# A change to a kernel

A Trainium2 kernel in raw Bass. Each change is traced through the code before it is run; then its result is given, and at the end why.

## The inputs

From the reference program:

~~~python
D_MODEL = 1024
BATCH = 1
SEQ = 1024
DEPTH = 2
N_EVEN = (DEPTH + 1) // 2
N_ODD = DEPTH // 2
DN_ALPHA = (2.0 * DEPTH) ** 0.25
DN_BETA = (8.0 * DEPTH) ** -0.25
RNN_WIDTH = D_MODEL // 2
RNN_HEADS = 8
RNN_HEAD_DIM = RNN_WIDTH // RNN_HEADS
CONV_WIDTH = 4
RG_C = 8.0
MLA_HEADS = 8
MLA_NOPE = 64
MLA_ROPE = 32
MLA_V = 64
MLA_Q_RANK = D_MODEL // 4
MLA_KV_RANK = D_MODEL // 8
MLA_WIDTH = MLA_HEADS * MLA_V
ROPE_THETA = 10000.0
Q_BLOCK = 128
AB_WIDTH = RNN_WIDTH + MLA_WIDTH
AB_IN = RNN_WIDTH + AB_WIDTH + MLA_Q_RANK + MLA_KV_RANK + MLA_ROPE
SSD_INNER = 2 * D_MODEL
SSD_HEAD_DIM = 64
SSD_HEADS = SSD_INNER // SSD_HEAD_DIM
SSD_GROUPS = 4
SSD_STATE = 128
SSD_CHUNK = 128
SSD_CONV_DIM = SSD_INNER + 2 * SSD_GROUPS * SSD_STATE
SSD_IN = SSD_INNER + SSD_CONV_DIM + SSD_HEADS
DEPTH_2 = 1
MIX_WIDTH = D_MODEL
ATTN_WIDTH = MIX_WIDTH // 2
SSM_WIDTH = MIX_WIDTH - ATTN_WIDTH
HEAD_DIM = 64
N_HEADS = ATTN_WIDTH // HEAD_DIM
BLOCK = 128
SSM_GROUP = 16
D_FF = 2816
def setup_inputs(seed=0):
    out = dict(first_inputs(seed))
    for name, value in second_inputs(seed + 1).items():
        if name != "x":
            out[name + "_2"] = value
    return out
def setup_inputs(seed=0):
    import zlib
    import numpy as np
    out = dict(_drawn_inputs(seed))
    spreads = {}
    factors = {'ab_conv_b': 2.693,
     'ab_gate_a_b': 8.0,
     'ab_gate_x_b': 8.0,
     'mla_q_norm': 8.0,
     'mla_kv_norm': 8.0,
     'ssd_conv_b': 4.148,
     'a_re_2': 200.0,
     'b_glu_2': 23.167,
     'ffn2_post_g_2': 3.542,
     'a_im_2': 33.296,
     'log_dt_2': 37.944,
     'b_re_2': 45.32,
     'b_im_2': 46.936,
     'c_re_2': 45.472,
     'c_im_2': 46.256}
    for name, (base, spread) in spreads.items():
        noise = np.random.default_rng([zlib.crc32(name.encode()), seed]).standard_normal(out[name].shape)
        drawn = base * np.exp(spread * noise) if base else spread * noise
        out[name] = __import__('jax').numpy.asarray(drawn.astype(out[name].dtype))
    for name, factor in factors.items():
        out[name] = (out[name] * factor).astype(out[name].dtype)
    return out
~~~

## The kernel

This version passes the check below. Parts that the changes do not touch are left out, as marked.

~~~python
import math
from contextlib import ExitStack
import numpy as np
import concourse.bass as bass
from concourse import mybir
F32 = mybir.dt.float32
F32R = mybir.dt.float32r
I32 = mybir.dt.int32
ALU = mybir.AluOpType
ACT = mybir.ActivationFunctionType
P = 128
SEQ = 1024
D = 1024
KT = D // P
TT = SEQ // P
HALF = 512
RNN = 512
MLA_HEADS, NOPE, ROPE = 8, 64, 32
Q_RANK, KV_RANK = 256, 128
AB_IN = RNN + 1024 + Q_RANK + KV_RANK + ROPE
MLA_SCALE = (NOPE + ROPE) ** -0.5
DN_ALPHA = 4.0 ** 0.25
# ... lines 23 to 35 left out
B_IN = 0
# ... lines 37 to 43 left out
    order = [(0, "in", j) for j in range(SSD_AHEAD)]
# ... lines 45 to 64 left out
    at = 0
# ... lines 66 to 75 left out
        self.eng, self.sem, self.n, self.i, self.per = eng, sem, 0, None, 0
# ... lines 77 to 80 left out
    def wait(self, mark=None):
        k = self.n if mark is None else mark
        self.eng.wait_ge(self.sem, k if self.i is None else k + self.i * self.per)
    def link(self, ins):
        self(ins)
        self.wait()
# ... lines 87 to 95 left out
def _build(nc, ctx, ins, out):
    sems = {}
    def sem(name):
        if name not in sems:
            sems[name] = ctx.enter_context(nc.semaphore(name))
        return sems[name]
    base = 16512
    def at(name, kib, shape, dt=F32):
        return nc.alloc_sbuf_tensor_at(name, shape, dt, offset=base + int(kib * 1024))
# ... lines 105 to 113 left out
    SM = at("SM", 28.25, [P, 320])
# ... lines 115 to 117 left out
    ACC = at("ACC", 32, [P, KT, SEQ])
# ... lines 119 to 122 left out
    T = [at(f"T{k}", 192 + 4 * k, [P, SEQ]) for k in range(3)]
    DTT = at("DTT", 204, [P, TT, SSD_HEADS])
    ADT = at("ADT", 205, [P, TT, SSD_HEADS])
    ECS = at("ECS", 206, [P, TT, SSD_HEADS])
# ... lines 127 to 138 stand in the diff
    SEL = at("SEL", 124, [16, TT, P])
# ... lines 140 to 142 left out
    WUQ = at("WUQ", 204, [P, 2, 2, P])
    WUKV = at("WUKV", 200, [P, 1024])
    WK = at("WK", 206, [P, 2, NOPE])
    COS = at("COS", 192, [P, SEQ])
    SIN = at("SIN", 196, [P, SEQ])
# ... lines 148 to 154 left out
    BTOK = at("BTOK", 152, [P, TT, P])
# ... lines 156 to 158 left out
    XTOK = at("XTOK", 176, [P, TT, GW])
# ... lines 160 to 168 left out
    MU = at("MU", 176, [P, 4, SEQ])
# ... lines 170 to 205 left out
    RPRE = T[2]
# ... lines 207 to 216 left out
    PS = [ctx.enter_context(nc.psum_tensor(f"PS{k}", [P, 1024], F32)) for k in range(2)]
    PA = ctx.enter_context(nc.psum_tensor("PA", [P, 1024], F32))
    PB = ctx.enter_context(nc.psum_tensor("PB", [P, 1024], F32))
    XRES = nc.dram_tensor("x_residual", [KT, P, SEQ], F32, kind="Internal").ap()
    HID_D = nc.dram_tensor("ffn_hidden", [2 * FT, P, HALF], F32, kind="Internal").ap()
    CS_D = nc.dram_tensor("ssd_decay_sums", [TT * SSD_HEADS, P], F32, kind="Internal").ap()
    def vec(name, k=0, n=1):
        a = VEC[name][0] + k
        return VT[:, a:a + n]
# ... lines 226 to 228 left out
    BLOCK_DONE = [sem(f"block_done{s}") for s in range(2)]
    PS_READ = [sem(f"ps_read{s}") for s in range(2)]
    def times(b, i=None, per=0):
        n = b // 2 + 1
        return n if i is None else n + i * (per // 2)
    def load_block(sp, b, src, cols=1024, i=None, per=0, kt=KT, view=None):
# ... lines 235 to 237 left out
        for dst, part in (view(WS[:, s]) if view else [(WS[:, s, 0:cols].rearrange("p (k c) -> p k c", k=kt), src)]):
            sp.dma_start(dst, part).then_inc(W_LOADED[s], 16)
    def split_hi(act, b, i=None, per=0, cols=1024):
# ... lines 241 to 246 left out
        nc.scalar.activation(WH[:, s, 0:cols], WS[:, s, 0:cols], ACT.Copy).then_inc(W_HI[s], 1)
    def split_lo(dve, b, i=None, per=0, cols=1024):
        if b >= B_END:
            return
        s, n = b % 2, times(b, i, per)
# ... lines 252 to 257 stand in the diff
        n = 16 * (b // 2 + 1)
        if b >= KR_BLOCK and b % 2 == KR_BLOCK % 2:
            n += 16 * (KR_DMAS - 1)
        return n if i is None else n + i * (8 * per)
    def half(h):
        return slice(0, SEQ) if h is None else slice(h * HALF, (h + 1) * HALF)
    def block_products(pe, b, hi, lo, kt=KT, i=None, per=0, after=None, width=P, h=None, ks=None):
# ... lines 265 to 270 left out
        for k in ks:
# ... lines 272 to 274 left out
            for j, (w, x) in enumerate(terms):
                for c in ([half(0), half(1)] if h is None else [half(h)]):
                    last = nc.tensor.matmul(PS[s][0:width, c], w[:, s, k * width:(k + 1) * width], x[:, k, c],
                                            start=(k == 0 and j == 0), stop=(k == kt - 1 and j == 2))
# ... lines 279 to 285 stand in the diff
        NORM[name] = (len(NORM), at_sq, kts)
        at_sq += kts
    def norm_squares(act, name, x, wait=None, i=None, bufs=T):
        turn, sq0, kts = NORM[name]
        d_sq = 0 if i is None else i * kts
        for k in range(kts):
            if wait:
                wait(k)
            if k >= 2:
                act.wait_ge(SUMMED, sq0 + k - 1 + d_sq)
            nc.scalar.activation(bufs[k % 2][:], x(k), ACT.Square).then_inc(SQ, 1)
    def norm_rstd(act, steps, name, n, eps, i=None, bufs=T):
        turn, sq0, kts = NORM[name]
        act.wait_ge(SUMMED, sq0 + kts + (0 if i is None else i * kts))
        steps.link(nc.scalar.activation(bufs[0][:], PA[:], ACT.Ln, bias=EP[:, eps:eps + 1], scale=1.0 / n))
        nc.scalar.activation(bufs[1][:], bufs[0][:], ACT.Exp, scale=-0.5).then_inc(RSTD, 1)
    def norm_rows(pe, name, i=None, bufs=T):
        turn, sq0, kts = NORM[name]
        d_sq = 0 if i is None else i * kts
        for k in range(kts):
            pe.wait_ge(SQ, sq0 + k + 1 + d_sq)
            for h in range(2):
                last = nc.tensor.matmul(PA[:, h * HALF:(h + 1) * HALF], ONES[:], bufs[k % 2][:, h * HALF:(h + 1) * HALF],
# ... lines 309 to 314 stand in the diff
        ms = nc.gpsimd.memset
# ... lines 316 to 324 left out
        st(sel(out=IDENT[:], in_=IDENT[:], compare_op=ALU.not_equal, fill=1.0, base=0, pattern=[[-1, P]], channel_multiplier=1))
        st(sel(out=CMASK[:], in_=CMASK[:], compare_op=ALU.is_ge, fill=NEG, base=0, pattern=[[-1, P]], channel_multiplier=1))
        st(sel(out=GT[:], in_=ONES[:], compare_op=ALU.is_gt, fill=0.0, base=0, pattern=[[-1, P]], channel_multiplier=1))
        st(sel(out=LE[:], in_=ONES[:], compare_op=ALU.is_ge, fill=0.0, base=0, pattern=[[1, P]], channel_multiplier=-1))
# ... lines 329 to 358 left out
        for dst, src in vec_loads():
# ... lines 360 to 364 left out
    XTURNED, XHI, XCOP = sem("x_tile_turned"), sem("x_tile_hi"), sem("x_tile_copied")
    PAB = (PA, PB)
# ... lines 367 to 369 left out
    def x_tensor(pe):
        pe.wait_ge(CONST, 1)
        for t in range(TT):
# ... lines 373 to 375 left out
            for k in range(KT):
                last = nc.tensor.transpose(PAB[t % 2][:, k * P:(k + 1) * P], XIN[:, t, k * P:(k + 1) * P], IDENT[:])
# ... lines 378 to 384 stand in the diff
            tok = slice(t * P, (t + 1) * P)
            dve.wait_ge(XTURNED, t + 1)
            nc.vector.tensor_copy(ACC[:, :, tok], PAB[t % 2][:].rearrange("p (k c) -> p k c", k=KT)).then_inc(XCOP, 1)
# ... lines 388 to 394 stand in the diff
    C3 = float(np.float32(2 * math.pi - C1 - C2))
# ... lines 396 to 406 left out
    def log1p_exp(st, q, s, e):
# ... lines 408 to 415 left out
        st.link(v.scalar_tensor_tensor(q, q, 1.0, s, ALU.add, ALU.mult))
# ... lines 417 to 429 stand in the diff
        for r in range(4):
            for half in range(2):
# ... lines 432 to 438 left out
        load_block(sp, KR_BLOCK, None, view=kr_view)
# ... lines 440 to 443 left out
    def rope_vector(dve, st, part):
        v = nc.vector
        lam = vec("lam", 0, 4)
        if part == 0:
            dve.wait_ge(ROPE_F, 1)
            st.link(v.tensor_copy(SM[:, 300:302], PB[:, 0:2]))
            st.link(v.tensor_copy(COS[RR], POSI[RR]))
            st.link(v.tensor_scalar(T[2][RR], COS[RR], SM[RR, 300:301], None, ALU.mult))
            wrap(st, SIN[RR], PB[RR], T[2][RR], 0.0)
        elif part == 1:
            wrap(st, COS[RR], PB[RR], T[2][RR], 0.25)
            v.tensor_copy(SM[:, 302:303], SM[:, 301:302]).then_inc(SMALL_V, 1)
        elif part == 2:
            dve.wait_ge(SMALL_A, TRIG)
            st.link(v.tensor_scalar(SIN[RR], SIN[RR], SM[RR, 301:302], None, ALU.mult))
            st.link(v.tensor_scalar(SM[:, 256:260], lam, -1.0, None, ALU.mult))
            v.tensor_tensor(SM[:, 260:264], SM[:, 256:260], lam, ALU.max).then_inc(SMALL_V, 1)
        else:
            dve.wait_ge(SMALL_A, LAM_EXP)
# ... lines 463 to 469 stand in the diff
            nc.scalar.activation(COS[RR], COS[RR], ACT.Sin)
            nc.scalar.activation(SIN[RR], SIN[RR], ACT.Sin).then_inc(SMALL_A, 1)
        else:
            act.wait_ge(SMALL_V, LAM_ABS)
            nc.scalar.activation(SM[:, 272:276], SM[:, 260:264], ACT.Exp, scale=-1.0).then_inc(SMALL_A, 1)
    def conv(st, dst, b, taps, bias, last_sem):
        v, src = nc.vector, PS[b % 2]
        st.link(v.tensor_scalar(dst, src[:], taps(3), bias, ALU.mult, ALU.add))
        for d in range(1, 4):
            i_ = v.scalar_tensor_tensor(dst[:, d:], src[:, :SEQ - d], taps(3 - d), dst[:, d:], ALU.mult, ALU.add)
# ... lines 480 to 529 stand in the diff
        for k, name in enumerate(("ab_gate_a_w", "ab_gate_x_w")):
# ... lines 531 to 577 stand in the diff
            self.queries, self.keys, self.values, self.bias, self.first, self.dst = queries, keys, values, bias, first, dst
        def chunks(self, u):
            p, qb = divmod(u, TT)
            return 12 * p + (qb if qb < 4 else 2 * qb - 4)
        def score_cols(self, qb):
            a = HALF if qb in (1, 3) else 0
# ... lines 584 to 589 stand in the diff
            a = self.score_cols(qb).start
            for c in range(0, qb + 1, 4):
# ... lines 592 to 596 left out
        def turn(self, pe, v, s, c):
            u, qb = self.u0 + v, v % TT
# ... lines 599 to 606 left out
        def weigh(self, pe, v):
# ... lines 608 to 612 left out
            for kb in range(qb + 1):
                for s in range(2):
                    last = nc.tensor.matmul(PB[HD * s:HD * s + HD, HALF + (qb % 4) * P:HALF + (qb % 4 + 1) * P], self.values(p, s, kb),
                                            PT[u % 2][:, s, kb * P:(kb + 1) * P], start=(kb == 0), stop=(kb == qb))
            last.then_inc(WEIGHTED, 1)
# ... lines 618 to 623 stand in the diff
# ... lines 624 to 632 left out
        def tensor(self, pe, v0, v1):
# ... lines 634 to 639 stand in the diff
                    self.turn(pe, t, 1, 0)
                    if t % TT >= 4:
                        self.turn(pe, t, 0, 1)
                if v >= v0 + 2:
                    self.weigh(pe, v - 2)
                if t is not None and t % TT >= 4:
                    self.turn(pe, t, 1, 1)
# ... lines 647 to 652 stand in the diff
            else:
                self.norm_spread(pe, p, part - 1)
        def copy_out(self, eng, v, s, c):
            u, qb = self.u0 + v, v % TT
# ... lines 657 to 663 left out
        def scalar(self, act, v0, v1):
            for v in range(v0, v1 + 1):
                if v > v0:
                    for c in range(1 if (v - 1) % TT < 4 else 2):
                        self.copy_out(act, v - 1, 0, c)
                if v == v1:
                    break
                u, (p, qb) = self.u0 + v, divmod(v, TT)
                w, col = self.score_cols(qb), 16 * (p % 2) + 2 * qb
                if qb == 0 and self.g0 + p >= 2:
                    act.wait_ge(NORM_T, self.g0 + p - 1)
                for s in range(2):
                    act.wait_ge(NEG_MAX, 2 * u + s + 1)
                    if self.chunks(u):
                        act.wait_ge(TURNED[s], self.chunks(u))
# ... lines 679 to 684 stand in the diff
                if v < v1:
                    u, (p, qb) = self.u0 + v, divmod(v, TT)
                    w = self.score_cols(qb)
                    dve.wait_ge(SCORED, u + 1)
                    for s in range(2):
                        if u >= 2:
                            dve.wait_ge(PROBS, 2 * u - 3 + s)
                        k = 2 * (u % 2) + s
                        st(tv.memset(SM[:, 31:32], 0.0))
                        st.link(tv.tensor_tensor_reduce(PS[s][:, w], PS[s][:, w], self.bias(p, s)[:, SEQ - (qb + 1) * P:], 1.0, NEG,
                                                        ALU.add, ALU.max, SM[:, k:k + 1]))
                        tv.tensor_scalar(SM[:, 8 + k:9 + k], SM[:, k:k + 1], -self.scale, None, ALU.mult).then_inc(NEG_MAX, 1)
                if v0 < v <= v1:
                    for c in range(1 if (v - 1) % TT < 4 else 2):
                        self.copy_out(dve, v - 1, 1, c)
                if v >= v0 + 2 and (v - 2) % 4 == 3:
                    self.read_out(dve, v - 2)
                p, k = v // TT - 1, v % TT
                if p >= 0 and v < v1 and k in (2, 3, 4):
                    self.norm_vector(dve, p, k - 2)
                self.between(dve, st, v)
# ... lines 706 to 734 left out
    SCORED, NEG_MAX, PROBS, WEIGHTED, OUT_READ = (sem("attention_" + n) for n in ("scored", "neg_max", "probs", "weighted", "out_read"))
    TURNED, TCOPIED = ([sem(f"attention_{n}{s}") for s in range(2)] for n in ("turned", "copied"))
    NORM_R, NORM_T, NORM_C, NORM_B, NORM_Y = (sem("attention_norm_" + n) for n in ("inverse", "turned", "rows", "spread", "applied"))
    SELECT = sem("selector_ready")
    def select_pool(pool, st):
        st.link(nc.gpsimd.memset(SEL[:], 0.0))
        sel = SEL[:].rearrange("p t (s c) -> p t s c", s=2)
        nc.gpsimd.affine_select(out=sel, in_=sel, compare_op=ALU.not_equal, fill=1.0, base=0, pattern=[[-2, TT], [-1, 2], [0, HD]],
                                channel_multiplier=1).then_inc(SELECT, 1)
    QN = sem("latents_normed")
# ... lines 745 to 846 stand in the diff
    def gate1_vector(dve, st):
        for k in range(KT):
# ... lines 849 to 855 stand in the diff
                nc.vector.tensor_tensor(T[k % 2][:], Y[:, k], G[:, k], ALU.mult).then_inc(GHI, 1)
            else:
                by_tile = lambda t: t.rearrange("p (t c) -> p t c", t=TT)
                nc.vector.tensor_tensor(by_tile(T[k % 2][:]), VTOK[:, :, (k - 4) * P:(k - 3) * P], by_tile(G[:, k]), ALU.mult).then_inc(GHI, 1)
# ... lines 860 to 876 left out
    def acc_vector(dve, st, b0, n=KT):
        for m in range(n):
            b = b0 + m
            dve.wait_ge(BLOCK_DONE[b % 2], times(b))
            nc.vector.tensor_tensor(ACC[:, m], ACC[:, m], PS[b % 2][:], ALU.add).then_inc(PS_READ[b % 2], 1)
            split_lo(dve, b + 2)
    def splits_scalar(act, b0, n):
# ... lines 884 to 890 stand in the diff
        dve.wait_ge(PS_READ[b_last % 2], times(b_last))
        st.link(v.tensor_tensor(T[2][:], ACC[:, 0], ACC[:, 1], ALU.add))
        for k in range(2, KT):
# ... lines 894 to 907 stand in the diff
        if split:
            for k in range(KT):
                if k == 0:
# ... lines 911 to 926 stand in the diff
                nc.scalar.activation(XH[:, k], ACC[:, k], ACT.Copy).then_inc(LNB, 1)
# ... lines 928 to 1190 left out
        dst = XTOK[:, :, f * P:(f + 1) * P] if f < 4 else BTOK[:]
# ... lines 1192 to 1270 left out
        tt = nc.gpsimd.tensor_tensor
# ... lines 1272 to 1313 left out
        dst = RP[:, h] if m == 0 else SQP[:, m % 2]
# ... lines 1315 to 1347 left out
        dst = RPRE[:, c] if k == 0 else SQQ[k % 2][:]
# ... lines 1349 to 1367 left out
        nc.scalar.activation(r, r, ACT.Exp, scale=-0.5).then_inc(Q_RSTD, 1)
# ... lines 1369 to 1476 left out
        for dst, src in parts:
# ... lines 1478 to 1488 left out
# ... lines 1489 to 1495 stand in the diff
# ... lines 1496 to 1506 left out
    QUAD_OF = {A11: "B11", S2: "T2", S1: "T1", S3: "T3", A12: "B21", A22: "T4", S4: "B22"}
    BANKS = ((PS[0][:, LO_H], PS[0][:, HI_H], PS[1][:, LO_H]), (PS[1][:, HI_H], PA[:, LO_H], PA[:, HI_H]))
    BANK_OF = {A11: 0, S2: 1, S1: 2, S3: 1, A12: 0, A22: 1, S4: 2}
# ... lines 1510 to 1553 left out
        last = (b0 + 4 * FFN_HEAD - 2, b0 + 4 * FFN_HEAD - 1)
# ... lines 1555 to 1630 left out
        for part in range(2):
# ... lines 1632 to 1683 left out
        dst, x, y, op = {S1: (S1F, "A21", "A22", ALU.add), S2: (S2F, S1F, "A11", ALU.subtract),
                         S3: (S3F, "A11", "A21", ALU.subtract), S4: (S1F, "A12", S2F, ALU.subtract)}[j]
# ... lines 1686 to 1726 left out
        for part in range(2):
# ... lines 1728 to 1777 left out
        v, tt = nc.vector, nc.vector.tensor_tensor
# ... lines 1779 to 1835 left out
        last = scaled(1, 0, r[0] if s == 0 else U3S[:])
# ... lines 1837 to 1878 left out
        for part in range(2):
# ... lines 1880 to 1945 left out
        tt = nc.vector.tensor_tensor
# ... lines 1947 to 1981 left out
    dil.scale = DIL_SCALE
# ... lines 1983 to 2010 left out
        for part in range(3):
# ... lines 2012 to 2023 left out
    dil.between = dil_between
# ... lines 2025 to 2029 left out
        for part in range(3):
# ... lines 2031 to 2061 left out
        tt = nc.gpsimd.tensor_tensor
# ... lines 2063 to 2095 left out
        tt = nc.vector.tensor_tensor
# ... lines 2097 to 2104 left out
        tt, stt, ts = v.tensor_tensor, v.scalar_tensor_tensor, v.tensor_scalar
# ... lines 2106 to 2149 left out
        tt, stt, ts = v.tensor_tensor, v.scalar_tensor_tensor, v.tensor_scalar
# ... lines 2151 to 2162 left out
        for _ in range(3):
# ... lines 2164 to 2356 left out
        st = Steps(pool, sem("pool_steps"))
# ... lines 2358 to 2378 left out
    @block.tensor
# ... lines 2380 to 2389 stand in the diff
        ssd_tensor(pe)
# ... lines 2391 to 2399 left out
    def _(act):
        st = Steps(act, sem("act_steps"))
# ... lines 2402 to 2409 stand in the diff
        ln_scalar(act, st, 0, "ln1", "ln1_b", True)
# ... lines 2411 to 2420 left out
    def _(dve):
        st = Steps(dve, sem("dve_steps"))
        x_vector(dve, st)
# ... lines 2424 to 2432 stand in the diff
# ... lines 2433 to 2453 left out
~~~

## The check

Each version is built for the chip and then run in the instruction-level simulator with its race detector on. The run must end, and the outputs must be finite and agree with the reference within bounds. A version can fail by a data race, a semaphore race, a deadlock, NaN or inf, wrong values, a read of memory that it has not written, or a refusal by the build. The simulator fills memory that was never written with NaN and refuses most reads of bytes that still belong to an earlier tile. The race detector takes semaphore waits and drains, with what follows from them, as order. Queue order serves between TensorE's matmuls and transposes, except in the row-tile case below; on another engine it does not order a compute instruction's write after an earlier compute instruction's read, whatever the distance. It also counts as data races, when nothing orders them, two engines on one PSUM bank and 32-partition quadrant, reads included; two matmuls from different row tiles of one tiling mode into one bank and quadrant; and two Pool instructions in which different Q7 cores both read or both write the same 16 partitions, the cores being counted from each operand's start partition. A wait on an engine's compute instruction covers its earlier compute instructions. Most reads of SBUF or PSUM bytes last written under another tensor's name are refused, padding included.

## Change 1, to the kernel above

~~~diff
--- before.py
+++ after.py
@@ -127,12 +127,14 @@
     XIN = at("XIN", 128, [P, TT, D])
     G = at("G", 128, [P, KT, SEQ])
     Y = at("Y", 160, [P, KT, SEQ])
-    RG = [at(f"RG{k}", 64 + 16 * k, [P, 4, SEQ]) for k in range(4)]
-    BD = at("BD", 112, [P, 2, 4, P])
-    NB = [at(f"NB{k}", 116 + 4 * k, [P, SEQ]) for k in range(3)]
+    RGR, RGI, RGAA = (at(n, 32 + 8 * k, [P, 2, SEQ]) for k, n in enumerate(("RGR", "RGI", "RGAA")))
+    RGSQ = at("RGSQ", 56, [P, SEQ])
+    BD = at("BD", 60, [P, 2, 4, P])
+    LB = [at(f"LB{k}", 152 + 4 * k, [P, SEQ]) for k in range(2)]
     POSI = at("POSI", 200, [P, SEQ], I32)
-    QT = at("QT", 64, [P, 2, SEQ])
-    KTT = at("KTT", 72, [P, 2, SEQ])
+    QT = [at(f"QT{k}", 64 - 32 * k, [P, 2, SEQ]) for k in range(2)]
+    KTT = [at(f"KTT{k}", 72 - 32 * k, [P, 2, SEQ]) for k in range(2)]
+    RTMP = at("RTMP", 48, [P, 2, SEQ])
     VTOK = at("VTOK", 80, [P, TT, 512])
     PP = at("PP", 96, [P, 2, SEQ])
     PT = [at(f"PT{k}", 104 + 8 * k, [P, 2, SEQ]) for k in range(2)]
@@ -252,6 +254,7 @@
         dve.wait_ge(W_HI[s], n)
         nc.vector.tensor_tensor(WL[:, s, 0:cols], WS[:, s, 0:cols], WH[:, s, 0:cols].bitcast(F32),
                                 ALU.subtract).then_inc(W_LO[s], 1)
+    LO_H, HI_H = slice(0, HALF), slice(HALF, SEQ)
     KR_BLOCK = B_IN + 15
     KR_DMAS = 8
     def load_count(b, i=None, per=0):
@@ -279,7 +282,7 @@
         if ks[-1] == kt - 1:
             last.then_inc(BLOCK_DONE[s], 1)
     SQ, SUMMED, RSTD = (sem(n) for n in ("squares", "squares_summed", "rstd"))
-    MSUM, MROW = sem("mean_summed"), sem("mean_row_sums")
+    MROW = sem("mean_row_sums")
     NORM = {}
     at_sq = 0
     for name, kts in (("q", 2), ("kv", 1), ("ln1", 8), ("g0", 4), ("g1", 4), ("g2", 4), ("g3", 4), ("ln2", 8)):
@@ -309,6 +312,7 @@
                                         start=(k == 0), stop=(k == kts - 1))
             last.then_inc(SUMMED, 1)
     X_OK = sem("x_parts")
+    AX_STORED, AX_LOADED = sem("scaled_x_stored"), sem("scaled_x_loaded")
     CONST, VECS = sem("constants"), sem("vectors_loaded")
     EPS6, EPS5 = 0, 1
     def const_pool(pool, st):
@@ -378,7 +382,7 @@
             last.then_inc(XTURNED, 1)
     def x_scalar(act):
         for t in range(TT):
-            act.wait_ge(XCOP, t + 1)
+            act.wait_ge(XCOP, 2 * t + 1)
             nc.scalar.activation(XH[:, :, t * P:(t + 1) * P], ACC[:, :, t * P:(t + 1) * P], ACT.Copy).then_inc(XHI, 1)
     def x_vector(dve, st):
         for t in range(TT):
@@ -388,7 +392,7 @@
             dve.wait_ge(XHI, t + 1)
             nc.vector.tensor_tensor(XL[:, :, tok], ACC[:, :, tok], XH[:, :, tok].bitcast(F32), ALU.subtract).then_inc(X_OK, 1)
             dve.wait_ge(X_OK, t + 1)
-            st(nc.vector.tensor_scalar(ACC[:, :, tok], ACC[:, :, tok], DN_ALPHA, None, ALU.mult))
+            nc.vector.tensor_scalar(ACC[:, :, tok], ACC[:, :, tok], DN_ALPHA, None, ALU.mult).then_inc(XCOP, 1)
     MAGIC, INV2PI = 12582912.0, 1.0 / (2.0 * math.pi)
     C1 = 6.28125
     C2 = float(np.float32(np.floor((2 * math.pi - C1) * 2 ** 20) / 2 ** 20))
@@ -417,13 +421,13 @@
         st.link(v.tensor_scalar(q, q, 2.0, None, ALU.mult))
     ROPE_F = sem("rope_columns")
     SMALL_V, SMALL_A = sem("small_by_vector"), sem("small_by_scalar")
-    ROPE_R, LAM_ABS, DTX, DTA, DTN, S5R, S5PW, MULT1 = range(1, 9)
+    ROPE_R, LAM_ABS, DECAY_R, DTX, DTA, DTN, S5R, S5PW, MULT1 = range(1, 10)
     TRIG, LAM_EXP, SWAP1, DTE, ALE, DTL, DTD, S5DT, S5T, MULT_LN = 1, 2, 3, 4, 5, 6, 10, 11, 15, 16
     RR = slice(NOPE, NOPE + ROPE)
     RS_ = slice(NOPE + ROPE, P)
     w_ab = ins["ab_w_in"][0].rearrange("(k p) c -> p k c", p=P)
     def in1_cols(j):
-        return j * P if j < 4 else (RNN + (j - 4) * P if j < 12 else RNN + 1024 + (j - 12) * P)
+        return j * P if j < 4 else (RNN + 1024 + (j - 4) * P if j < 7 else RNN + (j - 7) * P)
     def kr_view(ws):
         w = ws.rearrange("p (k c) -> p k c", k=KT)
         c0 = AB_IN - ROPE
@@ -463,7 +467,7 @@
             log1p_exp(st, SM[:, 264:268], SM[:, 268:272], SM[:, 272:276])
             st.link(v.tensor_scalar(SM[:, 256:260], SM[:, 256:260], 0.0, None, ALU.max))
             st.link(v.tensor_tensor(SM[:, 264:268], SM[:, 264:268], SM[:, 256:260], ALU.add))
-            st.link(v.tensor_scalar(SM[:, 264:268], SM[:, 264:268], -8.0, None, ALU.mult))
+            v.tensor_scalar(SM[:, 264:268], SM[:, 264:268], -8.0, None, ALU.mult).then_inc(SMALL_V, 1)
     def rope_scalar(act, part):
         if part == 0:
             act.wait_ge(SMALL_V, ROPE_R)
@@ -480,50 +484,96 @@
             if d < 3:
                 st.link(i_)
         i_.then_inc(last_sem, 1)
+    RG_AT = {7: 0, 8: 1, 12: 2, 13: 3}
     def in1_tensor(pe):
         pe.wait_ge(X_OK, TT)
         for j in range(16):
             block_products(pe, B_IN + j, XH, XL)
             if j == 1:
                 rope_tensor(pe)
-    def in1_scalar(act):
+            if j in RG_AT:
+                rg_tensor(pe, RG_AT[j])
+            if j == 9:
+                pe.wait_ge(RG_SCALAR, rg_gated(1))
+                norm_rows(pe, "q", bufs=LB)
+            if j == 11:
+                pe.wait_ge(RSTD, 1)
+                norm_rows(pe, "kv", bufs=LB)
+    def in1_scalar(act, st):
         for j in range(16):
             b = B_IN + j
-            if 4 <= j < 12:
+            if 7 <= j < 15:
+                if j == 13:
+                    act.wait_ge(QN, 3)
                 act.wait_ge(BLOCK_DONE[b % 2], times(b))
-                nc.scalar.activation(G[:, j - 4], PS[b % 2][:], ACT.Silu).then_inc(PS_READ[b % 2], 1)
+                nc.scalar.activation(G[:, j - 7], PS[b % 2][:], ACT.Silu).then_inc(PS_READ[b % 2], 1)
             if j == 15:
+                rg_roots(act, 2)
                 act.wait_ge(BLOCK_DONE[b % 2], times(b))
                 act.wait_ge(SMALL_V, ROPE_R)
                 nc.scalar.activation(T[2][RR], PS[b % 2][RS_], ACT.Copy).then_inc(SMALL_A, 1)
             split_hi(act, b + 2)
-            if j in (8, 10):
-                rope_scalar(act, (j - 8) // 2)
+            if j in (5, 6):
+                rope_scalar(act, j - 5)
+            if j in RG_AT:
+                rg_gates(act, RG_AT[j])
+            if j == 8:
+                norm_squares(act, "q", lambda k: Y[:, 4 + k], bufs=LB)
+                rg_decay(act, 0)
+            if j == 9:
+                rg_decay(act, 1)
+                norm_rstd(act, st, "q", Q_RANK, EPS6, bufs=LB)
+            if j == 10:
+                rg_roots(act, 0)
+                act.wait_ge(QN, 2)
+                norm_squares(act, "kv", lambda k: Y[:, 6], bufs=LB)
+            if j == 11:
+                norm_rstd(act, st, "kv", KV_RANK, EPS6, bufs=LB)
+            if j in (13, 14):
+                rg_decay(act, j - 11)
     def in1_vector(dve, st):
         dve.wait_ge(VECS1, N_VECS1)
         for j in range(16):
             b = B_IN + j
-            if not 4 <= j < 12:
+            if j < 7:
                 dve.wait_ge(BLOCK_DONE[b % 2], times(b))
             if j < 4:
                 conv(st, Y[:, j], b, lambda k: vec("conv_w", 4 * j + k), vec("conv_b", j), PS_READ[b % 2])
-            elif 12 <= j < 15:
-                nc.vector.tensor_copy(Y[:, j - 8], PS[b % 2][:]).then_inc(PS_READ[b % 2], 1)
+            elif j < 7:
+                nc.vector.tensor_copy(Y[:, j], PS[b % 2][:]).then_inc(PS_READ[b % 2], 1)
             elif j == 15:
+                rg_scan(dve, st, 2)
+                dve.wait_ge(BLOCK_DONE[b % 2], times(b))
                 st(nc.vector.tensor_tensor(Y[RR, 7], PS[b % 2][RR], COS[RR], ALU.mult))
                 dve.wait_ge(SMALL_A, SWAP1)
                 st.link(nc.vector.tensor_tensor(T[2][RR], T[2][RR], SIN[RR], ALU.mult))
                 nc.vector.tensor_tensor(Y[RR, 7], Y[RR, 7], T[2][RR], ALU.add).then_inc(PS_READ[b % 2], 1)
             split_lo(dve, b + 2)
-            if j in (5, 7, 9, 11):
-                rope_vector(dve, st, (j - 5) // 2)
+            if j in (3, 4, 6, 7):
+                rope_vector(dve, st, (3, 4, 6, 7).index(j))
+            if j == 9:
+                rg_inputs(dve, st, 0)
+                q_norm_vector(dve, st)
+                rg_inputs(dve, st, 1)
+            if j == 10:
+                rg_scan(dve, st, 0)
+            if j == 11:
+                kv_norm_vector(dve, st)
+            if j == 14:
+                rg_inputs(dve, st, 2)
+                rg_inputs(dve, st, 3)
     BDZ, BDL = sem("gate_weights_zeroed"), sem("gate_weights_loaded")
     RGP, RG_SCALAR, RG_VECTOR = (sem(n) for n in ("rg_products", "rg_by_scalar", "rg_by_vector"))
-    RGS, RGA, RGM = 0, 8, 16
-    RGW, RGU = 0, 4
-    RGR, RGI, RGAA = RG[0], RG[1], RG[2]
+    def rg_gated(t):
+        return 10 * (t // 2) + 2 * (t % 2) + 2
+    def rg_decayed(t):
+        return 10 * (t // 2) + 4 + 2 * (t % 2) + 2
+    def rg_rooted(t):
+        return 10 * (t // 2) + 8 + t % 2 + 1
     def rg_pool(pool):
-        pool.wait_ge(BLOCK_DONE[KR_BLOCK % 2], times(KR_BLOCK))
+        pool.wait_ge(XCOP, 2 * TT)
+        pool.dma_start(XRES.rearrange("k p t -> p k t"), ACC[:]).then_inc(AX_STORED, 16)
+        pool.wait_ge(AX_STORED, 16)
         nc.gpsimd.memset(BD[:], 0.0).then_inc(BDZ, 1)
     def rg_loads(sp):
         sp.wait_ge(BDZ, 1)
@@ -531,47 +581,51 @@
             w = ins[name][0].rearrange("(t r) i j -> r i t j", r=2)
             for r in range(2):
                 sp.dma_start(BD[64 * r:64 * r + 64, k, :, 64 * r:64 * r + 64], w[r]).then_inc(BDL, 16)
-    def rg_tensor(pe):
-        pe.wait_ge(BDL, 64)
-        for s in range(2):
-            pe.wait_ge(PS_READ[s], 8)
-        for t in range(4):
-            if t:
-                pe.wait_ge(RG_SCALAR, RGS + 2 * t)
-            for k in range(2):
-                for h in range(2):
-                    last = nc.tensor.matmul(PAB[k][:, h * HALF:(h + 1) * HALF], BD[:, k, t], Y[:, t, h * HALF:(h + 1) * HALF],
-                                            start=True, stop=True)
-                last.then_inc(RGP, 1)
-    def rg_scalar(act, st):
-        for t in range(4):
-            for k, (dst, b) in enumerate(((RGR, "ga_b"), (RGI, "gx_b"))):
-                act.wait_ge(RGP, 2 * t + k + 1)
-                nc.scalar.activation(dst[:, t], PAB[k][:], ACT.Sigmoid, bias=vec(b, t)).then_inc(RG_SCALAR, 1)
-        act.wait_ge(RG_SCALAR, RGS + 8)
-        for t in range(4):
-            c = SM[:, 264 + t:265 + t]
-            nc.scalar.activation(RGAA[:, t], RGR[:, t], ACT.Exp, scale=c).then_inc(RG_SCALAR, 1)
-            act.wait_ge(RG_SCALAR, RGA + 2 * t + 1)
-            nc.scalar.activation(RGR[:, t], RGR[:, t], ACT.Tanh, scale=c).then_inc(RG_SCALAR, 1)
-        q_norm_scalar(act, st)
-        for t in range(4):
-            act.wait_ge(RG_VECTOR, RGW + t + 1)
-            nc.scalar.activation(RGR[:, t], RGR[:, t], ACT.Sqrt, scale=-1.0).then_inc(RG_SCALAR, 1)
-        kv_norm_scalar(act, st)
-    def rg_vector(dve, st):
+    def rg_tensor(pe, t):
+        if t == 0:
+            pe.wait_ge(BDL, 64)
+            pe.wait_ge(SMALL_V, ROPE_R)
+            pe.wait_ge(PS_READ[(B_IN + 3) % 2], times(B_IN + 3))
+            pe.wait_ge(PS_READ[(B_IN + 2) % 2], times(B_IN + 2))
+        elif t == 2:
+            pe.wait_ge(RSTD, 2)
+        else:
+            pe.wait_ge(RG_SCALAR, rg_gated(t - 1))
+        for k in range(2):
+            for h in range(2):
+                last = nc.tensor.matmul(PAB[k][:, h * HALF:(h + 1) * HALF], BD[:, k, t], Y[:, t, h * HALF:(h + 1) * HALF],
+                                        start=True, stop=True)
+            last.then_inc(RGP, 1)
+    def rg_gates(act, t):
+        if t == 2:
+            act.wait_ge(RG_VECTOR, 4)
+        for k, (dst, b) in enumerate(((RGR, "ga_b"), (RGI, "gx_b"))):
+            act.wait_ge(RGP, 2 * t + k + 1)
+            nc.scalar.activation(dst[:, t % 2], PAB[k][:], ACT.Sigmoid, bias=vec(b, t)).then_inc(RG_SCALAR, 1)
+    def rg_decay(act, t):
+        c = SM[:, 264 + t:265 + t]
+        if t == 0:
+            act.wait_ge(SMALL_V, DECAY_R)
+        act.wait_ge(RG_SCALAR, rg_gated(t))
+        nc.scalar.activation(RGAA[:, t % 2], RGR[:, t % 2], ACT.Exp, scale=c).then_inc(RG_SCALAR, 1)
+        act.wait_ge(RG_SCALAR, rg_decayed(t) - 1)
+        nc.scalar.activation(RGR[:, t % 2], RGR[:, t % 2], ACT.Tanh, scale=c).then_inc(RG_SCALAR, 1)
+    def rg_roots(act, t0):
+        for t in (t0, t0 + 1):
+            act.wait_ge(RG_VECTOR, 4 * (t // 2) + t % 2 + 1)
+            nc.scalar.activation(RGR[:, t % 2], RGR[:, t % 2], ACT.Sqrt, scale=-1.0).then_inc(RG_SCALAR, 1)
+    def rg_inputs(dve, st, t):
+        v, j = nc.vector, t % 2
+        dve.wait_ge(RG_SCALAR, rg_decayed(t))
+        st.link(v.tensor_tensor(RGSQ[:], RGAA[:, j], RGAA[:, j], ALU.mult))
+        v.scalar_tensor_tensor(RGR[:, j], RGSQ[:], 1.0, RGR[:, j], ALU.add, ALU.mult).then_inc(RG_VECTOR, 1)
+        st.link(v.tensor_tensor(RGI[:, j], RGI[:, j], Y[:, t], ALU.mult))
+    def rg_scan(dve, st, t0):
         v = nc.vector
-        for t in range(4):
-            dve.wait_ge(RG_SCALAR, RGA + 2 * t + 2)
-            st.link(v.tensor_tensor(NB[0][:], RGAA[:, t], RGAA[:, t], ALU.mult))
-            v.scalar_tensor_tensor(RGR[:, t], NB[0][:], 1.0, RGR[:, t], ALU.add, ALU.mult).then_inc(RG_VECTOR, 1)
-            st.link(v.tensor_tensor(RGI[:, t], RGI[:, t], Y[:, t], ALU.mult))
-        q_norm_vector(dve, st)
-        for t in range(4):
-            dve.wait_ge(RG_SCALAR, RGM + t + 1)
-            st.link(v.tensor_tensor(RGI[:, t], RGI[:, t], RGR[:, t], ALU.mult))
-            v.tensor_tensor_scan(Y[:, t], RGAA[:, t], RGI[:, t], 0.0, ALU.mult, ALU.add).then_inc(RG_VECTOR, 1)
-        kv_norm_vector(dve, st)
+        for t in (t0, t0 + 1):
+            dve.wait_ge(RG_SCALAR, rg_rooted(t))
+            st.link(v.tensor_tensor(RGI[:, t % 2], RGI[:, t % 2], RGR[:, t % 2], ALU.mult))
+            v.tensor_tensor_scan(Y[:, t], RGAA[:, t % 2], RGI[:, t % 2], 0.0, ALU.mult, ALU.add).then_inc(RG_VECTOR, 1)
     class Attention:
         def __init__(self, turn, queries, keys, values, bias, first, dst):
             self.u0, self.g0 = 32 * turn, 4 * turn
@@ -584,6 +638,8 @@
             return slice(a, a + (qb + 1) * P)
         def scores(self, pe, v):
             u, (p, qb) = self.u0 + v, divmod(v, TT)
+            if qb == 0:
+                self.ready(pe, p)
             need = 2 * u if qb == 0 or qb >= 4 else 2 * u - 2
             if need > 0:
                 pe.wait_ge(PROBS, need)
@@ -618,6 +674,7 @@
         def norm_turn(self, pe, p):
             g = self.g0 + p
             pe.wait_ge(NORM_R, g + 1)
+            self.before_norm(pe, p)
             if g:
                 pe.wait_ge(NORM_Y, 2 * g)
             nc.tensor.transpose(PB[0:16, 0:P], SUMS[:, 16 * (g % 2):16 * (g % 2) + 16], IDENT[:]).then_inc(NORM_T, 1)
@@ -634,6 +691,7 @@
             for v in range(v0, v1 + 2):
                 if v < v1:
                     self.scores(pe, v)
+                    self.beside(pe, v, 0)
                 t = v - 1 if v0 < v <= v1 else None
                 if t is not None:
                     self.turn(pe, t, 0, 0)
@@ -647,6 +705,16 @@
                 p, k = v // TT - 1, v % TT
                 if p >= 0 and v < v1 and k in (2, 3, 4):
                     self.norm_tensor(pe, p, k - 2)
+                if v < v1:
+                    self.beside(pe, v, 1)
+        def ready(self, pe, p):
+            pass
+        def before_norm(self, pe, p):
+            pass
+        def beside(self, pe, v, part):
+            pass
+        def beside_scalar(self, act, v):
+            pass
         def norm_tensor(self, pe, p, part):
             if part == 0:
                 self.norm_turn(pe, p)
@@ -679,6 +747,7 @@
                     k = 8 + 2 * (u % 2) + s
                     nc.scalar.activation(PP[:, s, 0:(qb + 1) * P], PS[s][:, w], ACT.Exp, bias=SM[:, k:k + 1], scale=self.scale,
                                          accum_out=SUMS[:, col + s:col + s + 1]).then_inc(PROBS, 1)
+                self.beside_scalar(act, v)
         def vector(self, dve, st, v0, v1):
             tv = nc.vector
             for v in range(v0, v1 + 2):
@@ -745,102 +814,153 @@
     WQL = [sem(f"head_weights{s}") for s in range(2)]
     WKVL, VPROD, VCOP, QKP, QKC, QKR = (sem(n) for n in ("w_ukv_loaded", "v_products", "v_copied", "qk_products", "qk_copied", "qk_rotated"))
     ycols = lambda p, h: VTOK[:, 4 * h:4 * h + 4, p * P:(p + 1) * P]
-    mla = Attention(0, lambda p, s: QT[0:NOPE + ROPE, s], lambda p, s: KTT[0:NOPE + ROPE, s],
+    mla = Attention(0, lambda p, s: QT[(p + 1) % 2][0:NOPE + ROPE, s], lambda p, s: KTT[(p + 1) % 2][0:NOPE + ROPE, s],
                     lambda p, s, kb: VTOK[:, kb, p * P + HD * s:p * P + HD * s + HD], lambda p, s: BIAS, lambda p: YFIRST[:], ycols)
     mla.scale = MLA_SCALE
     w_uq = ins["mla_w_uq"][0].rearrange("(k p) c -> p k c", p=P)
     w_ukv = ins["mla_w_ukv"][0]
-    LB = (NB[1], NB[2])
-    def q_norm_scalar(act, st):
-        norm_squares(act, "q", lambda k: Y[:, 4 + k], bufs=LB)
-        norm_rstd(act, st, "q", Q_RANK, EPS6, bufs=LB)
-    def kv_norm_scalar(act, st):
-        act.wait_ge(QN, 2)
-        norm_squares(act, "kv", lambda k: Y[:, 6], bufs=LB)
-        norm_rstd(act, st, "kv", KV_RANK, EPS6, bufs=LB)
     def q_norm_vector(dve, st):
         dve.wait_ge(VECS, N_VECS)
         for name in ("f1_post", "f2_post"):
             st.link(nc.vector.tensor_scalar(vec(name, 0, 8), vec(name, 0, 8), 0.5, None, ALU.mult))
         dve.wait_ge(RSTD, 1)
         for k in range(2):
-            nc.vector.scalar_tensor_tensor(Y[:, 4 + k], Y[:, 4 + k], vec("qn", k), NB[2][:], ALU.mult, ALU.mult).then_inc(QN, 1)
+            nc.vector.scalar_tensor_tensor(Y[:, 4 + k], Y[:, 4 + k], vec("qn", k), LB[1][:], ALU.mult, ALU.mult).then_inc(QN, 1)
     def kv_norm_vector(dve, st):
         dve.wait_ge(RSTD, 2)
-        nc.vector.scalar_tensor_tensor(Y[:, 6], Y[:, 6], vec("kvn"), NB[2][:], ALU.mult, ALU.mult).then_inc(QN, 1)
+        nc.vector.scalar_tensor_tensor(Y[:, 6], Y[:, 6], vec("kvn"), LB[1][:], ALU.mult, ALU.mult).then_inc(QN, 1)
     def mla_loads(sp, st):
-        sp.wait_ge(PS_READ[1], 8)
-        sp.dma_start(WUKV[:], w_ukv).then_inc(WKVL, 16)
         sp.wait_ge(SMALL_A, TRIG)
         for s in range(2):
             head_weights(sp, 0, s)
-        sp.wait_ge(QN, 3)
+        sp.wait_ge(PS_READ[KR_BLOCK % 2], times(KR_BLOCK))
+        sp.dma_start(WUKV[:], w_ukv).then_inc(WKVL, 16)
         select_pool(sp, st)
         with sp.Fori(1, MLA_HEADS // 2) as i:
-            sp.wait_ge(QKP, 2 * i)
+            sp.wait_ge(QKP, 6 * i)
             for s in range(2):
                 head_weights(sp, i, s)
+        sp.wait_ge(SCORED, 24)
+        sp.wait_ge(QKR, 16)
+        sp.dma_start(ACC[:], XRES.rearrange("k p t -> p k t")).then_inc(AX_LOADED, 16)
     def head_weights(sp, i, s):
         c = (NOPE + ROPE) * 2 * i + (NOPE + ROPE) * s
         sp.dma_start(WUQ[:, s, :, 0:96], w_uq[:, :, bass.ds(c, 96)]).then_inc(WQL[s], 16)
         sp.dma_start(WUQ[:, s, :, 96:112], w_uq[:, :, bass.ds(c + 80, 16)]).then_inc(WQL[s], 16)
         sp.dma_start(WUQ[:, s, :, 112:128], w_uq[:, :, bass.ds(c + 64, 16)]).then_inc(WQL[s], 16)
         sp.dma_start(WK[:, s], w_ukv[:, bass.ds(2 * P * i + P * s, NOPE)]).then_inc(WQL[s], 16)
+    FIRST_ORDER, LATER_ORDER = (0, 1, 4, 5, 2, 3), (0, 1, 2, 3, 4, 5)
+    BESIDE = {(0, 1): 0, (1, 1): 1, (4, 1): 2, (5, 1): 3, (6, 0): 4, (6, 1): 5}
+    def chunk_order(i):
+        return LATER_ORDER if i else FIRST_ORDER
+    def chunk_bank(i, c):
+        return PB[:, LO_H] if i else (PS[0][:, LO_H], PS[0][:, HI_H], PS[1][:, LO_H], PS[1][:, HI_H], PB[:, LO_H], PB[:, HI_H])[c]
+    def queries_before(i, c):
+        order = chunk_order(i)
+        return 4 * i + sum(1 for x in order[:order.index(c)] if x < 4)
+    def project(pe, i, c):
+        bank, order = chunk_bank(i, c), chunk_order(i)
+        n = order.index(c)
+        if i:
+            last = order[n - 1] if n else chunk_order(i - 1)[5]
+            if last < 4:
+                pe.wait_ge(QKR, queries_before(i, c))
+            else:
+                pe.wait_ge(QKC, 6 * i + n)
+            if n == 0 and i == 1:
+                pe.wait_ge(QKC, 6)
+            if n == 2 and i >= 2:
+                pe.wait_ge(NORM_Y, 2 * (i - 1))
+        h = half(c % 2)
+        if c < 4:
+            pe.wait_ge(WQL[c // 2], 64 * i + 64)
+            for kt in range(2):
+                last = nc.tensor.matmul(bank, WUQ[:, c // 2, kt], Y[:, 4 + kt, h], start=(kt == 0), stop=(kt == 1))
+        else:
+            for s in range(2):
+                pe.wait_ge(WQL[s], 64 * i + 64)
+            last = nc.tensor.matmul(bank, WK[:].rearrange("p s c -> p (s c)"), Y[:, 6, h], start=True, stop=True)
+        last.then_inc(QKP, 1)
+    def project_scalar(act, i, c):
+        bank, h, t = chunk_bank(i, c), half(c % 2), (i + 1) % 2
+        act.wait_ge(QKP, 6 * i + chunk_order(i).index(c) + 1)
+        if c < 4:
+            nc.scalar.activation(QT[t][0:NOPE, c // 2, h], bank[0:NOPE], ACT.Copy)
+            nc.scalar.activation(RTMP[RR, c // 2, h], bank[RS_], ACT.Copy).then_inc(QKC, 1)
+        else:
+            nc.scalar.activation(KTT[t][0:NOPE, 0, h], bank[0:NOPE], ACT.Copy)
+            nc.scalar.activation(KTT[t][0:NOPE, 1, h], bank[NOPE:P], ACT.Copy).then_inc(QKC, 1)
+    def project_vector(dve, st, i, c):
+        if c >= 4:
+            return
+        tt = nc.vector.tensor_tensor
+        bank, h, t, s = chunk_bank(i, c), half(c % 2), (i + 1) % 2, c // 2
+        dve.wait_ge(QKC, 6 * i + chunk_order(i).index(c) + 1)
+        st(tt(QT[t][RR, s, h], bank[RR], COS[RR, h], ALU.mult))
+        st.link(tt(RTMP[RR, s, h], RTMP[RR, s, h], SIN[RR, h], ALU.mult))
+        tt(QT[t][RR, s, h], QT[t][RR, s, h], RTMP[RR, s, h], ALU.add).then_inc(QKR, 1)
+    def mla_ready(pe, p):
+        pe.wait_ge(QKR, 4 * p + 4)
+        pe.wait_ge(QKC, 6 * p + 6)
+    def mla_chunks(v):
+        p, k = divmod(v, TT)
+        return [] if p == 3 else [(part, p + 1, BESIDE[k, part]) for part in range(2) if (k, part) in BESIDE]
+    def mla_beside(pe, v, part):
+        for at_, i, c in mla_chunks(v):
+            if at_ == part:
+                project(pe, i, c)
+    def mla_beside_scalar(act, v):
+        for _, i, c in mla_chunks(v):
+            project_scalar(act, i, c)
+    def mla_between(dve, st, v):
+        if v < 4 * TT:
+            for _, i, c in mla_chunks(v):
+                project_vector(dve, st, i, c)
+    def mla_before_norm(pe, p):
+        if p < 2:
+            pe.wait_ge(QKR, 4 * (p + 2) + 2)
+    mla.before_norm = mla_before_norm
+    mla.ready, mla.beside, mla.beside_scalar, mla.between = mla_ready, mla_beside, mla_beside_scalar, mla_between
     def mla_tensor(pe):
+        pe.wait_ge(QN, 3)
+        for c in FIRST_ORDER:
+            if c in (0, 2):
+                b = KR_BLOCK - 1 if (KR_BLOCK - 1) % 2 == c // 2 else KR_BLOCK
+                pe.wait_ge(PS_READ[c // 2], times(b))
+            project(pe, 0, c)
         pe.wait_ge(WKVL, 16)
-        pe.wait_ge(RG_VECTOR, RGU + 4)
-        pe.wait_ge(QN, 3)
         for t in range(TT):
             if t >= 2:
                 pe.wait_ge(VCOP, t - 1)
-            nc.tensor.matmul(PAB[t % 2][:, 0:HALF].rearrange("p (h c) -> p h c", h=MLA_HEADS), Y[:, 6, t * P:(t + 1) * P],
+            nc.tensor.matmul(PA[:, half(t % 2)].rearrange("p (h c) -> p h c", h=MLA_HEADS), Y[:, 6, t * P:(t + 1) * P],
                              WUKV[:].rearrange("p (h c) -> p h c", h=MLA_HEADS)[:, :, NOPE:], start=True,
                              stop=True).then_inc(VPROD, 1)
         pe.wait_ge(VCOP, TT)
-        for i in range(MLA_HEADS // 2):
-            if i:
-                pe.wait_ge(OUT_READ, 2 * i)
-                pe.wait_ge(NORM_Y, 2 * i - 2)
-            for s, (q, k) in enumerate(((PA, PB), (PS[0], PS[1]))):
-                pe.wait_ge(WQL[s], 64 * i + 64)
-                for h in range(2):
-                    c = slice(h * HALF, (h + 1) * HALF)
-                    for kt in range(2):
-                        nc.tensor.matmul(q[:, c], WUQ[:, s, kt], Y[:, 4 + kt, c], start=(kt == 0), stop=(kt == 1))
-                    last = nc.tensor.matmul(k[0:NOPE, c], WK[:, s], Y[:, 6, c], start=True, stop=True)
-                last.then_inc(QKP, 1)
-            pe.wait_ge(QKR, 2 * i + 2)
-            if i == 0:
-                pe.wait_ge(SELECT, 1)
-            mla.tensor(pe, TT * i, TT * i + TT)
+        pe.wait_ge(SELECT, 1)
+        mla.tensor(pe, 0, 4 * TT)
         for part in range(3):
             mla.norm_tensor(pe, 3, part)
     def mla_scalar(act):
+        act.wait_ge(RG_VECTOR, 8)
+        for c in FIRST_ORDER:
+            project_scalar(act, 0, c)
         for t in range(TT):
             act.wait_ge(VPROD, t + 1)
-            nc.scalar.activation(VTOK[:, t], PAB[t % 2][:, 0:HALF], ACT.Copy).then_inc(VCOP, 1)
-        for i in range(MLA_HEADS // 2):
-            for s, (q, k) in enumerate(((PA, PB), (PS[0], PS[1]))):
-                act.wait_ge(QKP, 2 * i + s + 1)
-                nc.scalar.activation(QT[0:NOPE, s], q[0:NOPE], ACT.Copy)
-                nc.scalar.activation(PP[RR, s], q[RS_], ACT.Copy).then_inc(QKC, 1)
-            mla.scalar(act, TT * i, TT * i + TT)
+            nc.scalar.activation(VTOK[:, t], PA[:, half(t % 2)], ACT.Copy).then_inc(VCOP, 1)
+        mla.scalar(act, 0, 4 * TT)
     def mla_vector(dve, st):
         v = nc.vector
-        for s in range(2):
-            st(v.tensor_copy(KTT[RR, s], Y[RR, 7]))
+        dve.wait_ge(PS_READ[KR_BLOCK % 2], times(KR_BLOCK))
+        dve.wait_ge(RG_VECTOR, 8)
+        for t in (1, 0):
+            for s in range(2):
+                st(v.tensor_copy(KTT[t][RR, s], Y[RR, 7]))
+        for c in FIRST_ORDER:
+            project_vector(dve, st, 0, c)
         dve.wait_ge(VPROD, TT)
         st(v.memset(BIAS[:, 0:SEQ - P], 0.0))
         st.link(v.tensor_copy(BIAS[:, SEQ - P:], CMASK[:]))
-        for i in range(MLA_HEADS // 2):
-            for s, (q, k) in enumerate(((PA, PB), (PS[0], PS[1]))):
-                dve.wait_ge(QKP, 2 * i + s + 1)
-                st(v.tensor_copy(KTT[0:NOPE, s], k[0:NOPE]))
-                dve.wait_ge(QKC, 2 * i + s + 1)
-                st(v.tensor_tensor(QT[RR, s], q[RR], COS[RR], ALU.mult))
-                st.link(v.tensor_tensor(PP[RR, s], PP[RR, s], SIN[RR], ALU.mult))
-                v.tensor_tensor(QT[RR, s], QT[RR, s], PP[RR, s], ALU.add).then_inc(QKR, 1)
-            mla.vector(dve, st, TT * i, TT * i + TT)
+        mla.vector(dve, st, 0, 4 * TT)
         for part in range(3):
             mla.norm_vector(dve, 3, part)
     GHI = sem("gated")
@@ -849,7 +969,7 @@
             if k == 4:
                 dve.wait_ge(NORM_Y, 8)
             elif k == 0:
-                dve.wait_ge(RG_VECTOR, RGU + 4)
+                dve.wait_ge(RG_VECTOR, 8)
             if k >= 2:
                 dve.wait_ge(X_OK, TT + k - 1)
             if k < 4:
@@ -884,7 +1004,8 @@
         for b in range(b0, b0 + n):
             split_hi(act, b + 2)
     LN2RDY = sem("ln2_ready")
-    CEN, LNS, LNB = sem("centred"), sem("ln_scaled"), sem("ln_biased")
+    LN_VECTOR, LNB = sem("ln_by_vector"), sem("ln_biased")
+    MSUM, CEN, LNS, LN_TURN = 0, 1, 1 + KT, 1 + 2 * KT
     def ln_vector(dve, st, turn, name, g, b_last, split):
         v = nc.vector
         dve.wait_ge(PS_READ[(b_last - 1) % 2], times(b_last - 1))
@@ -894,14 +1015,14 @@
             i_ = v.tensor_tensor(T[2][:], T[2][:], ACC[:, k], ALU.add)
             if k < KT - 1:
                 st.link(i_)
-        i_.then_inc(MSUM, 1)
+        i_.then_inc(LN_VECTOR, 1)
         dve.wait_ge(MROW, turn + 1)
         for k in range(KT):
-            v.scalar_tensor_tensor(ACC[:, k], PB[:], -1.0 / D, ACC[:, k], ALU.mult, ALU.add).then_inc(CEN, 1)
+            v.scalar_tensor_tensor(ACC[:, k], PB[:], -1.0 / D, ACC[:, k], ALU.mult, ALU.add).then_inc(LN_VECTOR, 1)
         dve.wait_ge(RSTD, NORM[name][0] + 1)
         for k in range(KT + 2):
             if k < KT:
-                v.scalar_tensor_tensor(ACC[:, k], ACC[:, k], vec(g, k), T[1][:], ALU.mult, ALU.mult).then_inc(LNS, 1)
+                v.scalar_tensor_tensor(ACC[:, k], ACC[:, k], vec(g, k), T[1][:], ALU.mult, ALU.mult).then_inc(LN_VECTOR, 1)
             if split and k >= 2:
                 dve.wait_ge(LNB, 2 * k - 2)
                 v.tensor_tensor(XL[:, k - 2], ACC[:, k - 2], XH[:, k - 2].bitcast(F32), ALU.subtract).then_inc(X_OK, 1)
@@ -911,16 +1032,16 @@
                     dve.wait_ge(X_OK, 3 * KT)
                 st(v.tensor_scalar(ACC[:, k], ACC[:, k], DN_ALPHA, None, ALU.mult))
     def ln_tensor(pe, turn, name):
-        pe.wait_ge(MSUM, turn + 1)
+        pe.wait_ge(LN_VECTOR, LN_TURN * turn + MSUM + 1)
         for h in range(2):
             last = nc.tensor.matmul(PB[:, h * HALF:(h + 1) * HALF], ONES[:], T[2][:, h * HALF:(h + 1) * HALF], start=True, stop=True)
         last.then_inc(MROW, 1)
         norm_rows(pe, name)
     def ln_scalar(act, st, turn, name, b, split):
-        norm_squares(act, name, lambda k: ACC[:, k], wait=lambda k: act.wait_ge(CEN, KT * turn + k + 1))
+        norm_squares(act, name, lambda k: ACC[:, k], wait=lambda k: act.wait_ge(LN_VECTOR, LN_TURN * turn + CEN + k + 1))
         norm_rstd(act, st, name, D, EPS5)
         for k in range(KT):
-            act.wait_ge(LNS, KT * turn + k + 1)
+            act.wait_ge(LN_VECTOR, LN_TURN * turn + LNS + k + 1)
             nc.scalar.activation(ACC[:, k], ACC[:, k], ACT.Identity, bias=vec(b, k)).then_inc(LNB if split else LN2RDY, 1)
             if split:
                 act.wait_ge(LNB, 2 * k + 1)
@@ -1489,7 +1610,6 @@
     QUADS = 2 * FFN_QUADS
     A11, S2, S1, S3, A12, A22, S4 = range(7)
     T1, T2, T3, T4 = range(4)
-    LO_H, HI_H = slice(0, HALF), slice(HALF, SEQ)
     def quad(kind, name):
         x, t = {"hi": (XH, TQH), "lo": (XL, TQL), "f32": (XLF, TQF)}[kind]
         k, c = {"B11": (0, LO_H), "B12": (0, HI_H), "B21": (4, LO_H), "B22": (4, HI_H)}.get(name, (None, None))
@@ -2380,10 +2500,6 @@
     def _(pe):
         x_tensor(pe)
         in1_tensor(pe)
-        rg_tensor(pe)
-        pe.wait_ge(RG_SCALAR, RGS + 8)
-        norm_rows(pe, "q", bufs=LB)
-        norm_rows(pe, "kv", bufs=LB)
         mla_tensor(pe)
         out1_tensor(pe)
         ln_tensor(pe, 0, "ln1")
@@ -2402,8 +2518,7 @@
         x_scalar(act)
         split_hi(act, 0)
         split_hi(act, 1)
-        in1_scalar(act)
-        rg_scalar(act, st)
+        in1_scalar(act, st)
         mla_scalar(act)
         gate1_scalar(act)
         splits_scalar(act, B_OUT, KT)
@@ -2424,9 +2539,9 @@
         split_lo(dve, 0)
         split_lo(dve, 1)
         in1_vector(dve, st)
-        rg_vector(dve, st)
         mla_vector(dve, st)
         gate1_vector(dve, st)
+        dve.wait_ge(AX_LOADED, 16)
         acc_vector(dve, st, B_OUT)
         ln_vector(dve, st, 0, "ln1", "ln1_g", B_OUT + 7, True)
         ssd_vector(dve, st)
~~~

### Trace

1. The diff in order.
- Buffers: RGR/RGI/RGAA/RGSQ/BD go to KiB 32-64, inside ACC. LB goes to 152-160, inside G[:,6:8]. QT, KTT double at 64/72 and 32/40; RTMP is at 48.
- LO_H/HI_H move earlier. MSUM is no longer a semaphore. AX_STORED, AX_LOADED are new.
- x_scalar/x_vector: XCOP rises twice per tile.
- SMALL_V gains DECAY_R; in1_cols is permuted.
- in1_tensor/scalar/vector: RG gates, decay, scan and q/kv norms are interleaved.
- rg_pool: ACC is stored to XRES before the BD memset.
- rg_* counters are renumbered.
- Attention gains hooks ready, before_norm, beside, beside_scalar.
- MLA: projections run in six chunks beside the attention; ACC is reloaded.
- Layer norm: MSUM, CEN, LNS become counts on LN_VECTOR.
- Callers drop the separate RG passes and add the AX_LOADED wait.

2. XCOP. Tile t gives 2t+1 at the copy and 2t+2 at the scale. `act.wait_ge(XCOP, 2 * t + 1)` is met by copy t exactly, and the scale waits XHI and X_OK. The PE guard on PAB reuse in `x_tensor` stands in the left-out lines 373-375; whether it counts XCOP is not visible, so nothing is concluded from it.

3. Can RG buffers overwrite ACC before it is saved? Pool waits XCOP 16, stores, waits AX_STORED 16, then memsets BD. `rg_loads` waits BDZ, PE waits BDL 64, ACT waits RGP, DVE waits RG_SCALAR. Every writer of 32-64 descends from the store. The queue holding `rg_loads` is left out. BD is 2*4*128*4 = 4096 bytes, exactly 60-64.

4. in1_cols: 0-3 recurrent, 4-6 from RNN+1024, 7-14 from RNN, which is eight gate blocks. ACT writes G[:,0..7] and DVE writes Y[:,4..6]; both match.

5. PB at the first gate. DVE used PB as rope scratch in parts 0 and 1 (j=3,4). `pe.wait_ge(SMALL_V, ROPE_R)` follows part 1. PS_READ[1]>=2 and PS_READ[0]>=2 cover the convs of Y[:,3] and Y[:,2], and the earlier ones. The biases are reached after DVE's VECS1 wait, through the same kind of PS_READ chain as before.

6. SMALL_V: 1 at rope part 1, 2 at part 2, 3 at part 3. DVE part 2 (j=6) needs ACT's Sin of j=5. ACT part 1 (j=6) needs SMALL_V 2, and split_hi(8) precedes it, so DVE's split_lo(8) is served. Part 3 at j=7 closes the chain.

7. RG_SCALAR in ACT order: gates0 2, gates1 4, decay0 6, decay1 8, roots 9,10, gates2 12, gates3 14, decay2 16, decay3 18, roots 19,20. The helpers give gated(2)=12, decayed(0)=6, decayed(3)=18, rooted(2)=19. RG_VECTOR: inputs 1,2, scans 3,4, inputs 5,6, scans 7,8; roots(2) waits 5,6. All agree. gates2 waits RG_VECTOR 4, so both scan slots are free.

8. Does the interleave deadlock? DVE j=9 waits decay0 (ACT j=8), then RSTD 1. ACT j=9 needs SUMMED 2 from PE after block 9; PE needs RG_SCALAR 4 from ACT j=8. ACT j=10 waits RG_VECTOR 2, which DVE j=9 gives after q_norm. PE j=11 sums kv from squares of j=10, and ACT j=11 makes RSTD 2. PE j=12 waits RSTD 2. ACT j=13 waits QN 3, from DVE j=11. At the end ACT j=15 roots wait 6 from DVE j=14, and DVE j=15 scans wait 19,20 before block 15. No cycle appears.

9. LB against G: G[:,6] is written at j=13 after QN 3, which follows DVE's last LB[1] read and ACT's Exp. kv squares wait QN 2 before rewriting LB[0]. PA: q sums wait gated(1)=4, kv sums wait RSTD 1, gates2 wait RSTD 2.

10. First projection. c0 waits PS_READ[0] 8 and c2 waits PS_READ[1] 8. Is PB safe for c4, issued before c2? Block 14's ACT read (j=14) follows gates3 (j=13) on ACT, and a wait covers earlier instructions. QT[1], RTMP writes by ACT wait RG_VECTOR 8; DVE's KTT copies wait it too. KTT[0] lies over the old 64-128 input region; DVE has waited for block 15. The key chunk puts head 1 on bank[64:128] and ACT copies it to partitions 0-63, as the rope copy also shifts partitions.

11. PB low half for i=1: c0 waits QKR 4 and QKC 6. For c1, `queries_before` gives 5; c4 waits QKR 8, c5 waits QKC 11. For i=2, c0 waits QKC 12, c2 also NORM_Y 2. `before_norm` p=0 waits QKR 10, after c0 and c1 of i=2. p=1 waits 14. For p=2 no projection remains and mla_ready(3) saw QKC 24. The bank is never in use by a projection and a norm at once. The PSUM page of the Trainium skill says different engines collide per bank and quadrant; each handover here has a wait.

12. Attention cycle at k=6: PE issues c4 after scores, then turn(v-1), weigh(v-2), then c5 waiting QKC 6i+5. ACT reaches c4 after exps of v, needing NEG_MAX and TURNED of v-1, both already possible. At k=4 c2 waits NORM_Y, which DVE raises before `between`. At k=0 ready waits for 4p+4, 6p+6, finished at k=6 of the previous pair. It moves.

13. Slots: turn p reads QT[(p+1)%2], and projection i=p+1 writes QT[p%2], last read by turn p-1. QKP comes after those scores on PE. WUQ reload waits QKP 6i, after all six uses. The DMA waits are for full multiples, 64 per turn, as the skill's DMA page requires.

14. ACC reload waits SCORED 24 (turns 0,1,2, the last use of slot 1) and QKR 16 (all RTMP uses). Turn 3 uses slot 0 at 64-80. DVE waits AX_LOADED 16 before adding, under the name ACC. SEL at 124 is written after PS_READ[1] 8, hence after the last block product. WUKV over T[2] waits the same count, after the final T[2] read.

15. LN_VECTOR: 1+8+8 = 17 = LN_TURN. Turn 1 starts at 18; CEN k=0 waits 17+2, LNS k=7 waits 17+17. All match the DVE issue order. V products alternate two banks of PA with VCOP t-1.

16. Weighing: no printed line leaves an access open. The riskiest new access is the reload over QT1/KTT1/RTMP, closed by SCORED 24 with QKR 16. The residual doubt is the unprinted PAB guard and queue placement of `rg_loads`. The forecast is a pass.

Verdict before the run: it passes the check (chance of passing: 72 in 100).

### Result

The version passed the check. It also gave the right result on a Trainium2 chip.

## Why change 1 passed

A near version failed with a data race:

~~~text
PsumBankConflict: PSUM bank conflict (core 0): PE WRITE(PB) and the earlier Activation READ(PB) both use PSUM bank 6, partitions 0-31, and nothing orders them: the earlier instruction is Activation instruction #133 and engine PE is only synchronized with Activation instructions through #132.
Prior Instruction I-17940 : ACT Activation wait:S[qk_products]>=14 out=[dt.float32@QT1_85_set+512:[[2048, 64], [1, 512]]] in=[dt.float32@PB_set:[[1024, 64], [1, 512]], 0, 1, 0] func=ActivationFunctionType.Copy 
[cut]
~~~

From that version to this one:

~~~diff
--- before.py
+++ after.py
@@ -675,4 +675,5 @@
             g = self.g0 + p
             pe.wait_ge(NORM_R, g + 1)
+            self.before_norm(pe, p)
             if g:
                 pe.wait_ge(NORM_Y, 2 * g)
@@ -708,4 +709,6 @@
                     self.beside(pe, v, 1)
         def ready(self, pe, p):
+            pass
+        def before_norm(self, pe, p):
             pass
         def beside(self, pe, v, part):
@@ -914,4 +917,8 @@
             for _, i, c in mla_chunks(v):
                 project_vector(dve, st, i, c)
+    def mla_before_norm(pe, p):
+        if p < 2:
+            pe.wait_ge(QKR, 4 * (p + 2) + 2)
+    mla.before_norm = mla_before_norm
     mla.ready, mla.beside, mla.beside_scalar, mla.between = mla_ready, mla_beside, mla_beside_scalar, mla_between
     def mla_tensor(pe):
~~~

The weak place is the low half of `PB`, shared by the later projections (`chunk_bank` for `i >= 1`) and by the norm's `nc.tensor.transpose(PB[0:16, 0:P], ...)`. In pair p+1, `BESIDE` issues chunks 0 and 1 of i = p+2 at k = 0 and k = 1. At k = 2 the norm of pair p writes the same bank.

The near version lacked `before_norm`. Its message shows the scalar engine reading `PB` after `S[qk_products]>=14`. Since 14 = 6*2+1+1, that is i = 2, chunk 1, so p = 0. It writes `QT1` from column 512. PE was synchronized only through #132 and the reader is #133. PE's last related wait was QKR 9, before chunk 1, which covers chunk 0 only. The message names bank 6 and partitions 0-31, but prints only the reader; the PE write is likely this transpose.

`pe.wait_ge(QKR, 4 * (p + 2) + 2)` gives 10 for p = 0 and 14 for p = 1. DVE raises QKR after waiting on QKC, so both engines' reads are covered. For p = 2 no projection runs beside, and `mla_ready(pe, 3)` has already waited for QKR 16 and QKC 24. After the norm, chunk 2 waits `NORM_Y` at 2 or 4. The deciding rule, two engines on one bank and quadrant need an order, stands in the message and the Trainium skill's PSUM page.

The trace in hindsight. The forecast was right. Step 11 decided it: it recounted QKR 10 and 14, the NORM_Y wait and the p = 2 case, exactly the gap of the near version. Step 2 left the `PAB` guard in `x_tensor` open, and step 3 left the queue of `rg_loads` open, both on left-out lines; the pass shows no fault there in the checker's run, and the chip's result was right. Step 12's "both already possible" for the scalar engine's waits was asserted rather than traced; the run ended without deadlock.

To carry over. When projections are moved beside an attention loop and share a PSUM bank with its norm, check the handover in both directions: norm write after the last projection read by either engine, and next projection after the norm's reads. Do it for the first, middle and last pair.
